# A change to a kernel

A Trainium2 kernel in raw Bass. Each change is traced through the code before it is run; then its result is given, and at the end why.

## The inputs

From the reference program:

~~~python
D_MODEL = 1024
BATCH = 1
SEQ = 256
DEPTH = 1
D_MIX = D_MODEL
N_GROUPS = 4
GROUP_W = D_MIX // N_GROUPS
A_HEADS = 4
A_QK_DIM = GROUP_W // A_HEADS // 2
A_V_DIM = 2 * A_QK_DIM
B_HEADS = 4
B_HEAD_DIM = GROUP_W // B_HEADS
MOBA_BLOCK = 256
MOBA_TOPK = 3
C_HEADS = 4
C_V_DIM = GROUP_W // C_HEADS
C_K_DIM = C_V_DIM // 2
GLA_RANK = 16
GLA_TAU = 16.0
GLA_CHUNK = 64
D_WIDTH = GROUP_W
D_BLOCKS = 4
D_BLOCK_DIM = D_WIDTH // D_BLOCKS
CONV_W = 4
LRU_C = 8.0
N_EXPERTS = 32
TOP_K = 4
D_FF = D_MODEL
SWIGLU_ALPHA = 1.702
SWIGLU_LIMIT = 7.0
MOE_BLOCK = 128
Q_BLOCK = 128
EPS = 1e-6
A_Q = A_HEADS * 2 * A_QK_DIM
A_K = A_HEADS * 2 * A_QK_DIM
A_V = A_HEADS * A_V_DIM
B_Q = GROUP_W
B_K = GROUP_W
B_V = GROUP_W
C_Q = C_HEADS * C_K_DIM
C_K = C_HEADS * C_K_DIM
C_V = C_HEADS * C_V_DIM
C_G = GLA_RANK
C_R = C_HEADS * C_V_DIM
D_X = D_WIDTH
D_G = D_WIDTH
D_IN = A_Q + A_K + A_V + B_Q + B_K + B_V + C_Q + C_K + C_V + C_G + C_R + D_X + D_G
DEPTH_2 = 2
SSD_EXPAND = 2
def setup_inputs(seed=0):
    out = dict(first_inputs(seed))
    for name, value in second_inputs(seed + 1).items():
        if name != "x":
            out[name + "_2"] = value
    return out
def setup_inputs(seed=0):
    import zlib
    import numpy as np
    out = dict(_drawn_inputs(seed))
    spreads = {}
    factors = {'a_q_gain': 4.051,
     'a_k_gain': 4.673,
     'a_lam_k1': 3.68,
     'a_lam_q2': 200.0,
     'a_out_gain': 3.04,
     'b_q_gain': 8.0,
     'b_k_gain': 8.0,
     'c_b_g': 3.78,
     'c_out_gain': 4.027,
     'd_conv_b': 2.675,
     'd_b_a': 30.257,
     'd_b_x': 8.0,
     'router_b': 2.974,
     'exp_b_up': 8.0,
     'exp_b_down': 8.0,
     'ffn1_post_g_2': 3.593,
     'mix_post_g_2': 2.726,
     'ssd_d_2': 4.616,
     'ssd_norm_g_2': 3.051,
     's5_lambda_re_2': 64.0,
     's5_lambda_im_2': 24.496,
     's5_b_re_2': 34.368,
     's5_b_im_2': 35.064,
     's5_c_re_2': 34.488,
     's5_c_im_2': 34.488,
     's5_log_step_2': 25.68,
     'ffn2_pre_g_2': 4.119,
     'ffn2_post_g_2': 16.505}
    for name, (base, spread) in spreads.items():
        noise = np.random.default_rng([zlib.crc32(name.encode()), seed]).standard_normal(out[name].shape)
        drawn = base * np.exp(spread * noise) if base else spread * noise
        out[name] = __import__('jax').numpy.asarray(drawn.astype(out[name].dtype))
    for name, factor in factors.items():
        out[name] = (out[name] * factor).astype(out[name].dtype)
    return out
~~~

## The kernel

This version passes the check below. Parts that the changes do not touch are left out, as marked.

~~~python
from contextlib import ExitStack
import concourse.bass as bass
from concourse import mybir
P = 128
D = 1024
TOK = 256
TT = TOK // P
KT = D // P
W = 256
SLOTS = 6
TILES12 = 12 // SLOTS
NE = 32
TOPK = 4
BT = 64
OVER = 16
NB = NE + OVER
ESLOTS = 6
# ... lines 18 to 43 left out
NV1 = _n
# ... lines 45 to 50 left out
NV2 = _n
NV2A = V2["conv_w"]
def build(nc, a, out, upto=99):
    ctx = ExitStack()
    with ctx:
        def sb(name, shape, dt=F32):
            return ctx.enter_context(nc.sbuf_tensor(name, shape, dt))
        sems = {}
        def sem(name):
            if name not in sems:
                sems[name] = ctx.enter_context(nc.semaphore(name))
            return sems[name]
# ... lines 63 to 65 left out
        ffn_buf = sb("ffn_buf", [P, 2048])
        hidden = ffn_buf[:, 0:1024].rearrange("p (a b c) -> p a b c", b=2, c=W)
        gated = ffn_buf[:, 1024:2048].rearrange("p (a b c) -> p a b c", b=2, c=W)
        post_gain = sb("post_gain", [P, D])
        ident = sb("ident", [P, P])
# ... lines 71 to 78 left out
        itmp = sb("itmp", [P, P + 4 + NB], I32)
        vec1 = sb("vec1", [P, NV1])
        vec2 = sb("vec2", [P, NV2])
        small = sb("small", [P, 256])
        AW = 21568 + 12288
        with nc.sbuf_tensor("arena", [P, AW], F32) as arena:
            pass
        with ExitStack() as second:
            def alias(name, n, dt=F32):
                return second.enter_context(nc.sbuf_tensor(name, [P, n], dt))
# ... lines 89 to 103 left out
        def view(at, *shape, of=arena):
            n = 1
            for s in shape:
                n *= s
            assert at + n <= of.shape[1], (at, shape)
            v = of[:, at:at + n]
            if len(shape) == 2:
                v = v.rearrange("p (a b) -> p a b", b=shape[1])
            elif len(shape) == 3:
                v = v.rearrange("p (a b c) -> p a b c", b=shape[1], c=shape[2])
            return v
        def col(t, c):
            return t[:, c:c + 1]
        def bank(b, *shape):
            v = ps[:, b, :]
            n = 1
            for s in shape:
                n *= s
            v = v[:, 0:n]
            if len(shape) == 2:
                v = v.rearrange("p (a b) -> p a b", b=shape[1])
            elif len(shape) == 3:
                v = v.rearrange("p (a b c) -> p a b c", b=shape[1], c=shape[2])
            return v
        uT = view(0, KT, TOK)
        mean32 = view(33728, P)
        w_ready = [sem(f"w_ready{s}") for s in range(SLOTS)]
        w_used = sem("w_used")
        def load_tile(sp, T, rnd, src, by_rows=False):
# ... lines 133 to 135 left out
            sp.wait_ge(w_used, number + 1)
            sp.sem_inc(sem("slots_taken"), 1)
            if by_rows:
                dst = ring[:, s, :].rearrange("p (j n) -> p j n", n=D)
                src = src.rearrange("(j p) n -> p j n", p=P)
            else:
                dst = ring[:, s, :].rearrange("p (k n) -> p k n", n=W)
                src = src.rearrange("(k p) n -> p k n", p=P)
            sp.dma_start(dst, src).then_inc(w_ready[s], 16)
        def load_slot(sp, T, rnd, src, width=None):
            s = T % SLOTS
            rounds = rnd + T // SLOTS
            sp.wait_ge(w_used, rounds * SLOTS + s + 1)
            sp.sem_inc(sem("slots_taken"), 1)
            dst = ring[:, s, :] if width is None else ring[:, s, :].rearrange("p (j n) -> p j n", n=width)
            sp.dma_start(dst, src).then_inc(w_ready[s], 16)
# ... lines 152 to 160 stand in the diff
            sp.sem_inc(w_ready[s], 16)
        def landed(pe, T, rnd):
            pe.wait_ge(w_ready[T % SLOTS], (rnd + T // SLOTS + 1) * 16)
        def multiplied(eng, T, rnd):
            eng.wait_ge(w_used, (rnd + T // SLOTS + 1) * SLOTS + T % SLOTS + 1)
# ... lines 166 to 172 left out
        T_WOUT1 = T_ADA2 + 16
        T_MOE = T_WOUT1 + 4
# ... lines 175 to 203 left out
        def sp_program(sp):
            sp.sem_inc(w_used, SLOTS)
# ... lines 206 to 220 left out
                T += 1
            if upto < 2:
# ... lines 223 to 247 stand in the diff
            with sp.Fori(0, nl) as li:
                r = li * ROUNDS + (blocks - NE)
# ... lines 250 to 282 left out
        def pre_norm_act(act):
# ... lines 284 to 287 left out
            nc.scalar.activation(ss[:, 2:4], ss[:, 0:2], ACT.Sqrt, bias=eps, scale=1.0 / D).then_inc(
# ... lines 289 to 302 left out
        def post_norm_act(act, half, p, done):
            bias, scale = (eps_half, 4.0 / D) if half else (eps, 1.0 / D)
            for t in range(TT):
# ... lines 306 to 311 left out
                nc.scalar.activation(ss[:, 2 + t:3 + t], ss[:, t:t + 1], ACT.Sqrt, bias=bias, scale=scale).then_inc(
# ... lines 313 to 323 left out
        def rms_act(act, n):
            for t in range(TT):
# ... lines 326 to 331 left out
                nc.scalar.activation(ss[:, 2 + t:3 + t], ss[:, t:t + 1], ACT.Sqrt, bias=eps, scale=1.0 / D).then_inc(
# ... lines 333 to 351 left out
        def mix_u_act(act, n, gain, shift=None):
            for k in (2, 3, 6, 7):
                src = turned(act, n, k)
                nc.scalar.activation(uT[:, k, :], src, ACT.Identity, bias=shift(k) if shift else zero,
                                     scale=gain(k)).then_inc(sem("u_bank57"), 1)
# ... lines 357 to 366 left out
        def feature_tile(pe, T, rnd, b, rhs, part=None, strip=None):
# ... lines 368 to 377 left out
            return ins.then_inc(w_used, 1)
# ... lines 379 to 383 left out
        def split_upper(act, li, s, T, rnd):
# ... lines 385 to 387 left out
            nc.scalar.activation(MWH[s % 2], ring[:, T % SLOTS, :], ACT.Copy).then_inc(sem("split_upper"), 1)
        def split_lower(dve, li, s, T):
            dve.wait_ge(sem("split_upper"), li * NSPLIT + s + 1)
            nc.vector.tensor_tensor(MWL[s % 2], ring[:, T % SLOTS, :], MWH[s % 2].bitcast(F32),
                                    ALU.subtract).then_inc(w_used, 1)
        def split_feature_tile(pe, s, T, rnd, b, uh, ul, part=None):
# ... lines 394 to 418 left out
        def token_tile(pe, T, rnd, outs, lhs):
# ... lines 420 to 425 left out
            return ins.then_inc(w_used, 1)
        def constants(pool):
# ... lines 428 to 437 left out
            g.affine_select(out=ident[:], in_=ident[:], compare_op=ALU.not_equal, fill=1.0, base=0,
                            pattern=[[-1, P]], channel_multiplier=1)
            g.affine_select(out=mask_qk[:], in_=mask_qk[:], compare_op=ALU.is_ge, fill=NEG, base=0,
                            pattern=[[-1, P]], channel_multiplier=1)
            g.affine_select(out=tri[:, 0:P], in_=tri[:, 0:P], compare_op=ALU.is_ge, fill=0.0, base=0,
                            pattern=[[1, P]], channel_multiplier=-1)
# ... lines 444 to 452 left out
                pool.drain()
# ... lines 454 to 459 stand in the diff
            nc.vector.tensor_scalar(itmp[:, P + 1:P + 2], itmp[:, P:P + 1], 4, None, ALU.arith_shift_right)
            dve.drain()
            nc.vector.tensor_scalar(itmp[:, P + 1:P + 2], itmp[:, P + 1:P + 2], 1, None, ALU.bitwise_and)
# ... lines 463 to 466 left out
        stage = view(20480, P)
# ... lines 468 to 476 left out
        WT = view(11776, 8, 384)
# ... lines 478 to 490 stand in the diff
            cnt = 0
            def rows(name, src, n):
                nonlocal cnt
                dma(stage[V1[name]:V1[name] + n, :], src).then_inc(s, 16)
# ... lines 495 to 505 left out
            for name, n in (("a_q_gain", 32), ("a_k_gain", 32), ("b_q_gain", 64), ("b_k_gain", 64),
                            ("a_out_gain", 64), ("c_out_gain", 64)):
                for j in range(P // n):
                    r = V1[name]
                    dma(stage[r:r + 1, j * n:(j + 1) * n], a[name]).then_inc(s, 16)
# ... lines 511 to 523 left out
            dma(router, a["router_w"][0].rearrange("(k p) n -> p k n", p=P)).then_inc(s, 16)
            dma(routb, bcast(a["router_b"])).then_inc(s, 16)
# ... lines 526 to 537 left out
            nc.vector.memset(small[:, 254:255], 0.0).then_inc(sem("stage_used"), 1)
            nc.vector.memset(one, 1.0).then_inc(sem("zeroed"), 1)
# ... lines 540 to 547 stand in the diff
            nc.vector.tensor_tensor(mod_cols(0, 0, 16).rearrange("p (q c) -> p q c", c=4), ps[:, 0:4, 0:4],
                                    vec1[:, b:b + 16].rearrange("p (q c) -> p q c", c=4), ALU.add)
            mod_gain(dve, 0)
        def mod_gain(dve, half):
            dve.drain()
            g = V1[("norm1_g", "norm2_g")[half]]
            nc.vector.scalar_tensor_tensor(out=mod_cols(half, 8), in0=mod_cols(half, 8), scalar=1.0,
                                           in1=vec1[:, g:g + 8], op0=ALU.add, op1=ALU.mult).then_inc(
# ... lines 556 to 572 left out
        def mod_slice(pe, T, b, k):
# ... lines 574 to 578 left out
            ins.then_inc(w_used, 1)
# ... lines 580 to 598 left out
        def mod_pe(pe):
            pe.sem_inc(sem("tile_mm"), 1)
            pe.wait_ge(sem("cond_ready"), 1)
            for k in range(KT):
                mod_slice(pe, T_ADA + k, 0, k)
                if k == 5:
# ... lines 605 to 613 stand in the diff
        NF = len(WIN1_FEATURE)
        NCK = TOK // 64
# ... lines 616 to 687 left out
        def gla_out_pe(pe):
# ... lines 689 to 704 left out
            pe.sem_inc(e_used, ESLOTS - FREE_SLOTS)
# ... lines 706 to 761 left out
            ins.then_inc(sem("heads_out_raw"), 1)
        def v_token(dve, n, b, j):
# ... lines 764 to 770 stand in the diff
            act.drain()
            nc.scalar.activation(clam[:, 2:4], clam[:, 2:4], ACT.Ln, bias=one).then_inc(sem("lru_outputs"), 1)
# ... lines 773 to 791 left out
            nc.scalar.activation(E, E, ACT.Exp).then_inc(sem("decay_exps"), 1)
            act.wait_ge(sem("lam_sums"), 1)
            nc.scalar.activation(lam[:, 0:2], lam[:, 0:2], ACT.Exp).then_inc(sem("qk_rms"), 1)
            act.wait_ge(sem("lru_inputs"), 1)
            nc.scalar.activation(OC2, RG[:, 0, :, :], ACT.Tanh, scale=-1.0)
            nc.scalar.activation(OC, RG[:, 0, :, :], ACT.Exp).then_inc(sem("lru_outputs"), 1)
# ... lines 798 to 899 left out
        def attention_dve(dve):
            def read(r):
# ... lines 902 to 914 left out
                scale = (32 if r < 2 else 64) ** -0.5
# ... lines 916 to 959 left out
        def attention_act(act):
            for r in range(3):
                S, nmx, sums = S_of[r % 2], nmx_of[r % 2], sums_of[r % 2]
                act.wait_ge(sem("row_max"), r + 1)
                scale = (32 if r < 2 else 64) ** -0.5
                for q, c in ((0, slice(0, P)), (1, slice(P, 384))):
                    for i in range(4):
                        j = 4 * q + i
                        ins = nc.scalar.activation(S[:, i, c], S[:, i, c], ACT.Exp, bias=nmx[:, j:j + 1],
                                                   scale=scale, accum_out=sums[:, j:j + 1])
# ... lines 970 to 1055 left out
        def wout1_pe(pe):
# ... lines 1057 to 1069 left out
            ins.then_inc(w_used, 1)
            for n in range(1, 4):
# ... lines 1072 to 1079 left out
                ins.then_inc(w_used, 1)
# ... lines 1081 to 1087 left out
        def wout1_dve(dve):
            for t in range(TT):
                if t:
                    multiplied(dve, T_WOUT1 + 3, 0)
                else:
                    dve.wait_ge(sem("y_half"), 1)
                nc.vector.tensor_tensor(xn[:, t, :], y_ps[:, t, :], gmod[:, 0, :], ALU.mult)
# ... lines 1095 to 1108 stand in the diff
            pool.wait_ge(sem("x_new"), 2)
            by_half = a["exp_b_up"][0].rearrange("e (g h n) -> h e g n", g=2, h=2)
            for q in range(4):
                pool.dma_start(b_rows[32 * q:32 * q + 32], by_half[q // 2]).then_inc(sem("moe_small_in"), 16)
            pool.dma_start(b_down[0:NE, :], a["exp_b_down"][0]).then_inc(sem("moe_small_in"), 16)
        MOE_SMALL_IN = 16 * 5
        def blocks_of(eng):
            eng.wait_ge(sem("blocks"), 1)
            return eng.value_load(itmp[0:1, P + 3:P + 4], min_val=NE, max_val=NB)
        def router_pe(pe):
            for t in range(TT):
                for k in range(KT):
                    if t == 0:
                        u_strip(pe, 1, k)
                    ins = nc.tensor.matmul(bank(1, TT, NE)[:, t, :], uT[:, k, t * P:(t + 1) * P], router[:, k, :],
                                           start=(k == 0), stop=(k == KT - 1))
            ins.then_inc(sem("router_mm"), 1)
            for t in range(TT):
# ... lines 1127 to 1133 stand in the diff
            nc.tensor.matmul(o[:, 0, :], tri[:, 0:P], m[:, 0, :], start=True, stop=True)
            nc.tensor.matmul(o[:, 1, :], tri[:, P:2 * P], m[:, 0, :], start=True, stop=False)
            nc.tensor.matmul(o[:, 1, :], tri[:, 0:P], m[:, 1, :], start=False, stop=True)
            nc.tensor.matmul(o[:, 2, :], tri[:, P:2 * P], m[:, 0, :], start=True, stop=False)
            nc.tensor.matmul(o[:, 2, :], tri[:, P:2 * P], m[:, 1, :], start=False, stop=True).then_inc(
                sem("router_mm"), 1)
# ... lines 1140 to 1142 left out
            ins.then_inc(sem("router_mm"), 1)
            pe.wait_ge(sem("router_step"), 4)
            pe.wait_ge(sem("moe_small_in"), MOE_SMALL_IN)
            for t in range(TT):
                for h in range(2):
                    nc.tensor.matmul(ps[:, 2 * t + h, :], gT[0:NE, t * P:(t + 1) * P],
                                     b_down[0:NE, 512 * h:512 * h + 512], start=True, stop=False,
                                     skip_group_check=True)
# ... lines 1151 to 1157 stand in the diff
            nc.vector.memset(halves, 0.0)
            nc.vector.memset(rank[:, :, NE:], -1.0)
# ... lines 1160 to 1166 stand in the diff
            for h in range(2):
                nc.vector.memset(halves[64 * h:64 * h + 64, 64 * h:64 * h + 64], 1.0)
            nc.vector.tensor_copy(lane, itmp[:, P + 2:P + 3])
            dve.drain()
            nc.vector.tensor_scalar(owner[:, 0:NE], iota_t[:, 0:NE], lane, None, ALU.is_equal)
            dve.wait_ge(sem("moe_small_in"), MOE_SMALL_IN)
            nc.vector.tensor_copy(b_parts, b_rows)
            dve.drain()
# ... lines 1175 to 1180 stand in the diff
            for t in range(TT):
                nc.vector.max(m8[:, t, :], L[:, t, :])
# ... lines 1183 to 1200 left out
            nc.vector.tensor_tensor(R[:, 1, :, :], R[:, 1, :, :], R[:, 2, :, :], ALU.add).then_inc(
# ... lines 1202 to 1206 left out
            nc.vector.tensor_reduce(rs[:, :, 1:2], gates, AX, ALU.add)
            dve.drain()
            nc.vector.reciprocal(rs[:, :, 2:3], rs[:, :, 1:2])
            dve.drain()
# ... lines 1211 to 1217 stand in the diff
            nc.vector.tensor_scalar(more[:, 0, :], o[:, TT, :], float(BT), None, ALU.is_gt)
            for k in (1, 2):
                nc.vector.tensor_scalar(more[:, k, :], o[:, TT, :], float((k + 1) * BT), None, ALU.is_gt)
# ... lines 1221 to 1224 left out
            nc.vector.tensor_tensor(more[:, 0, :], more[:, 0, :], more[:, 2, :], ALU.add)
            dve.drain()
            nc.vector.tensor_tensor_scan(more[:, 1, :], R[:, 4, 0, :], more[:, 0, :], 0.0, ALU.mult, ALU.add)
            dve.drain()
# ... lines 1229 to 1235 stand in the diff
            each = iota_t[:, 0:OVER].unsqueeze(2).to_broadcast([P, OVER, NE])
            nc.vector.tensor_tensor(past, until, each, ALU.is_le)
# ... lines 1238 to 1250 left out
            nc.vector.tensor_scalar(of[:, 2, :], of[:, 2, :], float(BT), None, ALU.mult).then_inc(sem("blocks"), 1)
# ... lines 1252 to 1262 left out
        def passes_mm(out_, wh, wl, xh, xl, w_is_lhs, start, stop, skip):
            for n, (w_, x_) in enumerate(((wh, xh), (wh, xl), (wl, xh))):
                ins = nc.tensor.matmul(out_, w_ if w_is_lhs else x_, x_ if w_is_lhs else w_,
# ... lines 1266 to 1286 stand in the diff
            def pick():
                for k in range(KT):
# ... lines 1289 to 1292 left out
            def up_slice(w, k):
                for g, b in ((0, B_GATE), (1, B_LIN)):
                    for h in range(2):
                        cs = slice(D * g + HALF * h, D * g + HALF * h + HALF)
                        ins = nc.tensor.matmul(ps[BT * h:BT * h + BT, b, :], xe[:, k, :], w[:, cs], start=False,
                                               stop=(k == KT - 1), skip_group_check=True)
                    if k == KT - 1 and g == 0:
                        ins.then_inc(sem("expert_up"), 1)
                return ins
# ... lines 1302 to 1314 left out
                return ins
            blocks = blocks_of(pe)
# ... lines 1317 to 1323 stand in the diff
                    nc.tensor.matmul(bank((B_GATE, B_LIN)[g], HALF), pick_bias, b_parts[:, g, :], start=True, stop=False,
# ... lines 1325 to 1332 stand in the diff
                        up_slice(ring[:, T % SLOTS, :], k).then_inc(w_used, 1)
                pe.wait_ge(sem("sel_g_ready"), b + 1)
# ... lines 1335 to 1340 left out
                pe.wait_ge(sem("y_copied"), b + 1)
# ... lines 1342 to 1348 stand in the diff
                pe.wait_ge(sem("picked_read"), b + 2)
                for c in range(4):
# ... lines 1351 to 1356 stand in the diff
            return blocks - NE
        def experts_act(act):
            def copy_picked(count):
                act.wait_ge(sem("picked"), count)
                nc.scalar.activation(xe, bank(B_PICK, KT, BT), ACT.Copy).then_inc(sem("picked_read"), 1)
            blocks = blocks_of(act)
            copy_picked(1)
            with act.Fori(0, blocks) as b:
                act.wait_ge(sem("expert_gate"), b + 1)
                nc.scalar.activation(X_sig, X_gate, ACT.Sigmoid, scale=1.702).then_inc(sem("expert_sigmoid"), 1)
                copy_picked(b + 2)
                act.wait_ge(sem("hidden_turned"), b + 1)
                nc.scalar.activation(hidden_t.rearrange("p c h n -> p (c h n)"), bank(B_GATE, HALF), ACT.Copy).then_inc(
                    sem("hidden_t"), 1)
                act.wait_ge(sem("put_mm"), b + 1)
                nc.scalar.activation(scat, bank(B_TURN, TOK), ACT.Copy).then_inc(sem("scat_ready"), 1)
                multiplied(act, T_MOE + SLOTS - 1, b)
                nc.scalar.activation(y_sb, bank(B_PICK, HALF), ACT.Copy).then_inc(sem("y_copied"), 1)
            return blocks - NE
        def experts_dve(dve):
# ... lines 1377 to 1382 left out
            def choose_bias(b):
                v.tensor_scalar(pick_bias, halves, owner[:, b], None, ALU.mult).then_inc(sem("bias_ready"), 1)
            blocks = blocks_of(dve)
            dve.sem_inc(sem("sel_g_turned"), 1)
            choose(slice(0, 1))
            choose_bias(slice(0, 1))
            overflow_dve(dve)
            with dve.Fori(0, blocks) as b:
                dve.wait_ge(sem("picked"), b + 1)
                choose(bass.ds(b + 1, 1))
# ... lines 1393 to 1399 left out
                v.tensor_scalar(X_gate, bank(B_GATE, HALF), 7.0, None, ALU.min).then_inc(sem("expert_gate"), 1)
                multiplied(dve, T_MOE + KT - ESLOTS - 1, b)
                v.tensor_scalar(X_lin, bank(B_LIN, HALF), 7.0, -7.0, ALU.min, ALU.max)
                dve.drain()
# ... lines 1404 to 1410 stand in the diff
        Xtok = view(29760, TT, 2 * D)
# ... lines 1412 to 1417 left out
        stage_b = view(20608, P)
# ... lines 1419 to 1423 left out
        step = small[:, 144:176]
# ... lines 1425 to 1438 left out
        def layer_loads(pool, li):
# ... lines 1440 to 1442 left out
            pool.sem_inc(sem("slots_taken"), 1)
# ... lines 1444 to 1450 left out
            dma(stage_b[0:96, :], a["ssd_conv_w_2"][li].rearrange("k (r p) -> (k r) p", p=P)).then_inc(s, 16)
            dma(stage_b[96:128, :], a["s5_lambda_im_2"][li].rearrange("(j g) n -> j (g n)", g=2)).then_inc(s, 16)
            at = 0
            for name in ("ssd_dt_bias_2", "ssd_a_log_2", "ssd_d_2", "s5_log_step_2"):
                n = a[name].shape[1]
                dma(stage_c[:, at:at + n], bcast(a[name][bass.ds(li, 1), :])).then_inc(s, 16)
# ... lines 1457 to 1459 left out
            pool.sem_inc(sem("slots_taken"), 1)
# ... lines 1461 to 1474 left out
        def post_gain_load(pool, p, src):
            if not isinstance(p, int):
                pool.wait_ge(sem("x_new"), p + 3)
                pool.sem_inc(sem("slots_taken"), 1)
            pool.dma_start(post_gain[:], bcast(src)).then_inc(sem("post_gain_in"), 16)
# ... lines 1480 to 1490 stand in the diff
            for g in range(2):
# ... lines 1492 to 1499 left out
        def layer_start_act(act, li):
            act.wait_ge(sem("stage_in"), (li + 1) * STAGE_IN)
            nc.scalar.activation(a_neg, stage_c[:, 32:64], ACT.Exp).then_inc(sem("a_exp"), 1)
# ... lines 1503 to 1520 left out
        def ffn_down_pe(pe, T, T0, rnd, count, par, last):
            multiplied(pe, T, rnd)
            pe.wait_ge(sem("hidden_parts"), count)
# ... lines 1524 to 1563 left out
        def ffn_first_upper(act, T0, r):
            landed(act, T0, r)
            nc.scalar.activation(WH[0], ring[:, T0 % SLOTS, :], ACT.Copy).then_inc(sem("tile_upper"), 1)
        def ffn_first_lower(dve, T0, r, nf):
            dve.wait_ge(sem("tile_upper"), nf * NT + 1)
            nc.vector.tensor_tensor(WL[0], ring[:, T0 % SLOTS, :], WH[0].bitcast(F32), ALU.subtract).then_inc(w_used, 1)
# ... lines 1570 to 1599 left out
        def ffn_dve(dve, T0, r, nf, n, gain, extra=None):
            v = nc.vector
            def lower(idx, count, T):
                dve.wait_ge(sem("tile_upper"), nf * NT + count + 1)
                v.tensor_tensor(WL[idx % 3], ring[:, T % SLOTS, :], WH[idx % 3].bitcast(F32), ALU.subtract
                                ).then_inc(w_used, 1)
# ... lines 1606 to 1631 left out
        TURN = 6.283185
# ... lines 1633 to 1651 left out
        lam_re = vec2[:, V2["lam_re"]:V2["lam_re"] + 32]
# ... lines 1653 to 1658 left out
        def s5_params_dve(dve, li):
            v = nc.vector
            dve.wait_ge(sem("s5_in"), (li + 1) * S5_IN)
            for k in range(2):
# ... lines 1663 to 1681 stand in the diff
            v.tensor_scalar(c_cos, c_half, -2.0, 1.0, ALU.mult, ALU.add)
            dve.drain()
            v.tensor_tensor(c_fr, c_tanh, c_cos, ALU.mult)
# ... lines 1685 to 1691 stand in the diff
            v.tensor_tensor(c_t2, lam_im, lam_im, ALU.mult)
            dve.drain()
            v.tensor_tensor(c_t1, c_t1, c_t2, ALU.add)
# ... lines 1695 to 1713 left out
            def blocks(m):
# ... lines 1715 to 1733 left out
            v.tensor_tensor(blocks(pair_C[0]), t4[0], t4[1], ALU.add)
            v.tensor_tensor(blocks(pair_C[1]), t4[2], t4[3], ALU.subtract)
# ... lines 1736 to 1748 stand in the diff
            s5_u(act, r, 1)
            s5_u(act, r, 2)
# ... lines 1751 to 1759 left out
        def s5_turned(act, li, i, dst):
            for k in range(4):
                act.wait_ge(sem("s5_turned"), li * 13 + 4 * i + k + 1)
                ins = nc.scalar.activation(dst[k // 2][:, 4 * (k % 2):4 * (k % 2) + 4, :], bank(4 + k, 4, P), ACT.Copy,
                                           scale=-1.0 if i == 0 and k >= 2 else 1.0)
# ... lines 1765 to 1862 left out
        def s5_angles(dve, li, g, t):
# ... lines 1864 to 1874 left out
        def s5_dve(dve, li):
# ... lines 1876 to 1922 left out
        def s5_tables(act, li, g):
# ... lines 1924 to 1930 stand in the diff
            nc.scalar.activation(sin_t[k], phase, ACT.Sin, scale=TURN)
            for o in range(4):
                mag = tile_cols(c_t4, g)[:, o, :].unsqueeze(2).to_broadcast([P, 2, TC])
# ... lines 1934 to 1938 left out
            nc.scalar.activation(cos_t[k], cos_t[k], ACT.Copy, bias=1.0, scale=-2.0).then_inc(
                sem("s5_tables"), 1)
        def s5_act(act, li, r):
# ... lines 1942 to 2146 left out
        def ssd_dve(dve, li, r):
# ... lines 2148 to 2176 left out
            def scale(g):
# ... lines 2178 to 2241 left out
        def ssd_act(act, li, r):
# ... lines 2243 to 2255 left out
            for u in range(8):
# ... lines 2257 to 2266 left out
                nc.scalar.activation(M, M, ACT.Exp, scale=-1.0).then_inc(sem("decayed"), 1)
# ... lines 2268 to 2296 left out
        block = ctx.enter_context(nc.Block())
# ... lines 2298 to 2317 left out
        def _(act):
# ... lines 2319 to 2331 left out
            if upto >= 3:
                for li in range(LAYERS):
                    r = li * ROUNDS + extra
                    def gains(name):
                        return lambda k: col(vec2, V2[name] + k)
                    if li == 0:
# ... lines 2338 to 2344 stand in the diff
                    rms_act(act, li * 3 + 3)
                    mix_u_act(act, li * 3 + 3, gains("mix_pre_g"))
# ... lines 2347 to 2360 left out
        def _(dve):
# ... lines 2362 to 2372 left out
            if upto >= 2:
                rms_dve(dve, 1)
                mix_u_dve(dve, 1, lambda k: col(modc, 24 + k), lambda k: col(modc, 16 + k))
                router_dve(dve)
                extra = experts_dve(dve)
                dve.wait_ge(sem("moe_out"), 1)
                moe_residual_dve(dve)
            if upto >= 3:
                for li in range(LAYERS):
# ... lines 2382 to 2401 left out
        def _(pe):
# ... lines 2403 to 2410 left out
            if upto >= 3:
                with pe.Fori(0, LAYERS) as li:
# ... lines 2413 to 2423 left out
                    for n in range(NPAD):
                        landed(pe, L_PAD + n, r)
                        multiplied(pe, L_PAD + n - 1, r)
                        pe.sem_inc(w_used, 1)
# ... lines 2428 to 2441 left out
~~~

## The check

Each version is built for the chip and then run in the instruction-level simulator with its race detector on. The run must end, and the outputs must be finite and agree with the reference within bounds. A version can fail by a data race, a semaphore race, a deadlock, NaN or inf, wrong values, a read of memory that it has not written, or a refusal by the build. The simulator fills memory that was never written with NaN and refuses most reads of bytes that still belong to an earlier tile.

## Change 1, to the kernel above

~~~diff
--- before.py
+++ after.py
@@ -152,9 +152,13 @@
         EAT = 21440
         e_ready = [sem(f"e_ready{s}") for s in range(ESLOTS)]
         e_used = sem("e_used")
+        o_ready = [sem(f"o_ready{s}") for s in range(ESLOTS)]
         FREE_SLOTS = 4
+        PAIRS = NE // 2 - 1
         def eslot(k):
             return view(EAT + 2048 * k, 2048)
+        def oslot(k):
+            return ffn_buf[:] if k == 5 else view(8192 + 2048 * k, 2048)
         def skip_tile(sp, T, rnd):
             s = T % SLOTS
             sp.wait_ge(w_used, (rnd + T // SLOTS) * SLOTS + s + 1)
@@ -223,25 +227,39 @@
                 return
             up = a["exp_w_up"].rearrange("a e k n -> (a e) k n")
             dn = a["exp_w_down"].rearrange("a e k n -> (a e) k n")
-            def block_loads(b, e):
-                for k in range(KT):
-                    if k < ESLOTS:
-                        sp.wait_ge(e_used, b * ESLOTS + k + 1)
-                        sp.sem_inc(sem("slots_taken"), 1)
-                        sp.dma_start(eslot(k), up[e, k * P:(k + 1) * P, :]).then_inc(e_ready[k], 16)
+            def up_loads(count, e, odd):
+                for k in range(ESLOTS):
+                    if count is None:
+                        sp.wait_ge(w_used, (T_WOUT1 + 3) // SLOTS * SLOTS + SLOTS + (T_WOUT1 + 3) % SLOTS + 1)
                     else:
-                        load_slot(sp, T_MOE + k - ESLOTS, b, up[e, k * P:(k + 1) * P, :])
+                        sp.wait_ge(e_used, count + k + 1)
+                    sp.sem_inc(sem("slots_taken"), 1)
+                    dst, landed_at = (oslot(k), o_ready[k]) if odd else (eslot(k), e_ready[k])
+                    sp.dma_start(dst, up[e, k * P:(k + 1) * P, :]).then_inc(landed_at, 16)
+            def late_loads(b, e):
+                for k in range(ESLOTS, KT):
+                    load_slot(sp, T_MOE + k - ESLOTS, b, up[e, k * P:(k + 1) * P, :])
                 for c in range(4):
                     rows = dn[e].rearrange("(h c p) n -> c p h n", h=2, c=4)[c]
                     load_slot(sp, T_MOE + KT - ESLOTS + c, b, rows, D)
             sp.sem_inc(e_used, FREE_SLOTS)
-            with sp.Fori(0, NE) as b:
-                block_loads(b, b)
+            up_loads(0, 0, False)
+            late_loads(0, 0)
+            up_loads(None, 1, True)
+            with sp.Fori(0, PAIRS - 1) as i:
+                up_loads(i * (2 * ESLOTS) + ESLOTS, i * 2 + 2, False)
+                late_loads(i * 2 + 1, i * 2 + 1)
+                up_loads(i * (2 * ESLOTS) + 2 * ESLOTS, i * 2 + 3, True)
+                late_loads(i * 2 + 2, i * 2 + 2)
+            up_loads((NE - 3) * ESLOTS, NE - 2, False)
+            late_loads(NE - 3, NE - 3)
+            late_loads(NE - 2, NE - 2)
             blocks = blocks_of(sp)
             sp.wait_ge(sem("blocks"), 2)
-            with sp.If(blocks > NE):
-                with sp.Fori(NE, blocks) as b:
-                    block_loads(b, sp.value_load(itmp[0:1, bass.ds(b + (P + 4), 1)], min_val=0, max_val=NE - 1))
+            with sp.Fori(NE - 1, blocks) as b:
+                e = sp.value_load(itmp[0:1, bass.ds(b + (P + 4), 1)], min_val=0, max_val=NE - 1)
+                up_loads(b * ESLOTS, e, False)
+                late_loads(b, e)
             if upto < 3:
                 return
             nl = LAYERS
@@ -454,6 +472,7 @@
             g.memset(reset64[:].rearrange("p (c t) -> p c t", t=64)[:, :, 0:1], 0.0)
             g.iota(itmp[:, 0:P], pattern=[[1, P]], base=0, channel_multiplier=0)
             g.iota(itmp[:, P:P + 1], pattern=[[0, 1]], base=0, channel_multiplier=1)
+            g.iota(itmp[:, P + 3 + NE:P + 4 + NE], pattern=[[0, 1]], base=NE - 1, channel_multiplier=0)
             pool.drain()
             g.tensor_copy(iota_t[:], itmp[:, 0:P]).then_inc(sem("consts"), 1)
         def glmask_dve(dve):
@@ -478,13 +497,12 @@
         S_of = (view(6144, 4, 384), view(14848, 4, 384))
         yT = view(16384, KT, TOK)
         hid_flat = ffn_buf[:, 0:1024]
-        gat_flat = ffn_buf[:, 1024:2048]
         wg2 = hid_flat[:, 0:128]
         wcg = hid_flat[:, 128:256].rearrange("p (k n) -> p k n", n=16)
         wbd = hid_flat[:, 256:768].rearrange("p (w t n) -> p w t n", w=2, t=2)
         lamv = hid_flat[:, 768:896].rearrange("p (a b) -> p a b", b=32)
-        router = gat_flat[:, 0:256].rearrange("p (k n) -> p k n", n=NE)
-        routb = gat_flat[:, 256:288]
+        router = view(20992, KT, NE)
+        routb = view(21248, NE)
         def small_loads_1(pool):
             dma = pool.dma_start
             s = sem("vec1_in")
@@ -540,8 +558,8 @@
         def mod_cols(half, k, n=8):
             return modc[:, 16 * half + k:16 * half + k + n]
         def mod_first_dve(dve):
-            dve.wait_ge(sem("vec1_turned"), 1)
-            nc.vector.tensor_copy(vec1[:, 0:NV1], bank(1, P)[:, 0:NV1]).then_inc(sem("vec1_copied"), 1)
+            dve.wait_ge(sem("vec_turned"), 1)
+            nc.vector.tensor_copy(vec1[:, 0:NV1], bank(1, P)[:, 0:NV1]).then_inc(sem("vec_copied"), 1)
             dve.drain()
             b = V1["sh0"]
             dve.wait_ge(sem("mod_turned"), 1)
@@ -605,9 +623,9 @@
                     pe.wait_ge(sem("consts"), 1)
                     rms_pe(pe, 0)
             pe.wait_ge(sem("vec1_in"), VEC1_IN)
-            nc.tensor.transpose(bank(1, P), stage, ident[:]).then_inc(sem("vec1_turned"), 1)
+            nc.tensor.transpose(bank(1, P), stage, ident[:]).then_inc(sem("vec_turned"), 1)
             pe.wait_ge(sem("mod_rows"), 1)
-            pe.wait_ge(sem("vec1_copied"), 1)
+            pe.wait_ge(sem("vec_copied"), 1)
             mod_turn(pe, 0, 0, 0, 16).then_inc(sem("mod_turned"), 1)
         col1 = {n: vec1[:, V1[n]:V1[n] + 1] for n in V1}
         glow = view(20608, TOK)
@@ -764,7 +782,7 @@
             multiplied(dve, T_WIN1 + NF + n, 0)
             nc.vector.tensor_copy(V_tok[:, j, :, :], bank(b, 2, W)).then_inc(sem("v_tok"), 1)
         def win1_act(act):
-            act.wait_ge(sem("vec1_copied"), 1)
+            act.wait_ge(sem("vec_copied"), 1)
             nc.scalar.activation(clam[:, 0:2], lamc, ACT.Abs)
             act.drain()
             nc.scalar.activation(clam[:, 2:4], clam[:, 0:2], ACT.Exp, scale=-1.0)
@@ -1095,14 +1113,14 @@
                 dve.drain()
                 nc.vector.tensor_tensor(x[:, t, :], x[:, t, :], xn[:, t, :], ALU.add).then_inc(
                     sem(("x_half", "x_new")[t]), 1)
-        b_down = view(13312, D)
-        b_rows = view(12288, 2, 512)
+        b_down = post_gain
+        b_rows = view(18432, 2, 512)
         b_parts = u_upper[:, 0:1024].rearrange("p (g n) -> p g n", g=2)
         pick_bias = u_upper[:, 1024:1152]
-        L = view(14336, TT, NE)
-        R = view(14400, 5, TT, NE)
-        gates = view(14720, TT, NE)
-        gT = view(14848, TOK)
+        L = view(3200, TT, NE)
+        R = view(3264, 5, TT, NE)
+        gates = view(3584, TT, NE)
+        gT = view(3648, TOK)
         m8 = small[:, 100:116].rearrange("p (t n) -> p t n", t=2)
         rs = small[:, 116:124].rearrange("p (t n) -> p t n", t=2)
         def moe_small_loads(pool):
@@ -1127,7 +1145,7 @@
                 for k in range(KT):
                     ins = nc.tensor.transpose(bank(4 + 2 * t + k // 4, 4, P)[:, k % 4, :],
                                               uT[:, k, t * P:(t + 1) * P], ident[:])
-            ins.then_inc(sem("h_turned"), 1)
+            ins.then_inc(sem("router_mm"), 1)
             pe.wait_ge(sem("router_step"), 2)
             m = R[:, 1, :, :]
             o = bank(3, TT + 1, NE)
@@ -1151,7 +1169,7 @@
         def router_act(act):
             act.wait_ge(sem("router_step"), 1)
             nc.scalar.activation(R[:, 0, :, :], R[:, 0, :, :], ACT.Exp).then_inc(sem("h_rows"), 1)
-            act.wait_ge(sem("h_turned"), 1)
+            act.wait_ge(sem("router_mm"), 2)
             nc.scalar.activation(xn.rearrange("p a b -> p (a b)"), ps[:, 4:8, :].rearrange("p a b -> p (a b)"),
                                  ACT.Copy).then_inc(sem("h_rows"), 1)
         def router_dve(dve):
@@ -1160,7 +1178,6 @@
             nc.vector.memset(gate[:, :, NE:], 0.0)
             nc.vector.memset(owner[:, NB:], 0.0)
             nc.vector.memset(scat, 0.0)
-            nc.vector.memset(y_sb, 0.0).then_inc(sem("y_copied"), 1)
             nc.vector.memset(small[:, 248:249], 0.0).then_inc(sem("scat_ready"), 1)
             nc.vector.tensor_scalar(itmp[:, P + 2:P + 3], itmp[:, P:P + 1], NE - 1, None, ALU.bitwise_and)
             dve.drain()
@@ -1175,6 +1192,7 @@
             for h in range(2):
                 lo = slice(64 * h + 32, 64 * h + 64)
                 nc.vector.tensor_tensor(b_parts[lo], b_rows[lo], b_parts[lo].bitcast(F32), ALU.subtract)
+            nc.vector.memset(y_sb, 0.0).then_inc(sem("y_copied"), 1)
             dve.wait_ge(sem("router_mm"), 1)
             nc.vector.tensor_tensor(L, bank(1, TT, NE), routb.unsqueeze(1).to_broadcast([P, TT, NE]), ALU.add)
             dve.drain()
@@ -1211,7 +1229,7 @@
             nc.vector.tensor_tensor(gates, gates, rs[:, :, 2:3].to_broadcast([P, TT, NE]), ALU.mult).then_inc(
                 sem("router_step"), 1)
             dve.drain()
-            dve.wait_ge(sem("router_mm"), 2)
+            dve.wait_ge(sem("router_mm"), 3)
             o = bank(3, TT + 1, NE)
             nc.vector.tensor_tensor(rank[:, :, 0:NE], o[:, 0:TT, :], R[:, 1, :, :], ALU.mult)
             nc.vector.tensor_copy(gate[:, :, 0:NE], gates)
@@ -1229,7 +1247,7 @@
             nc.vector.tensor_scalar(more[:, 3, 0:1], more[:, 1, NE - 1:NE], float(NE), None, ALU.add)
             dve.drain()
             nc.vector.tensor_copy(itmp[:, P + 3:P + 4], more[:, 3, 0:1]).then_inc(sem("blocks"), 1)
-            dve.wait_ge(sem("router_mm"), 3)
+            dve.wait_ge(sem("router_mm"), 4)
             nc.vector.tensor_copy(gT[0:NE, :], bank(2, TOK)[0:NE, :]).then_inc(sem("router_step"), 1)
         def overflow_dve(dve):
             until = more[:, 1, :].unsqueeze(1).to_broadcast([P, OVER, NE])
@@ -1266,21 +1284,21 @@
                                        start=start and n == 0, stop=stop and n == 2, skip_group_check=skip)
             return ins
         HALF = 512
-        xe = view(6144, KT, BT)
-        sel = view(6656, TT, BT)
-        sel_g = view(6784, TT, 2, BT)
-        scat = view(7040, TOK)
-        y_sb = view(7296, HALF)
-        hidden_t = view(7808, 4, 2, BT)
-        X_gate, X_sig, X_lin, X_out = (view(8320 + HALF * k, HALF) for k in range(4))
-        rank = view(10368, TT, NB + 2)
-        gate = view(10468, TT, NB + 2)
-        owner = view(10568, NB + 2)
-        halves = view(10624, P)
-        past = view(10752, OVER, NE)
-        part = view(11264, OVER, NE)
-        more = view(11776, 4, NE)
-        of = view(11904, 4, OVER)
+        X_gate, X_lin, X_sig = (view(HALF * k, HALF) for k in range(3))
+        hidden_t = view(2 * HALF, 4, 2, BT)
+        xe = view(3 * HALF, KT, BT)
+        rank = view(6144, TT, NB + 2)
+        gate = view(6244, TT, NB + 2)
+        owner = view(6344, NB + 2)
+        halves = view(6400, P)
+        past = view(6528, OVER, NE)
+        part = view(7040, OVER, NE)
+        more = view(7552, 4, NE)
+        of = view(7680, 4, OVER)
+        sel = view(7744, TT, BT)
+        scat = view(7872, TOK)
+        y_sb = view(18432, HALF)
+        sel_g = view(18944, TT, 2, BT)
         lane = small[:, 124:125]
         B_GATE, B_LIN, B_PICK, B_TURN = 4, 5, 6, 7
         def experts_pe(pe):
@@ -1317,7 +1335,7 @@
             pe.wait_ge(sem("h_rows"), 2)
             pe.wait_ge(sem("sel_ready"), 1)
             pick()
-            with pe.Fori(0, blocks) as b:
+            def block(b, loads, odd):
                 pe.wait_ge(sem("picked_read"), b + 1)
                 pe.wait_ge(sem("bias_ready"), b + 1)
                 for g in range(2):
@@ -1325,8 +1343,8 @@
                                      skip_group_check=True)
                 for k in range(KT):
                     if k < ESLOTS:
-                        pe.wait_ge(e_ready[k], (b + 1) * 16)
-                        up_slice(eslot(k), k).then_inc(e_used, 1)
+                        pe.wait_ge(o_ready[k] if odd else e_ready[k], loads * 16)
+                        up_slice(oslot(k) if odd else eslot(k), k).then_inc(e_used, 1)
                     else:
                         T = T_MOE + k - ESLOTS
                         landed(pe, T, b)
@@ -1342,7 +1360,7 @@
                 pick()
                 pe.wait_ge(sem("expert_hidden"), b + 1)
                 for c in range(4):
-                    ins = nc.tensor.transpose(bank(B_GATE, 4, P)[:, c, :], X_out[:, c * P:(c + 1) * P], ident[:])
+                    ins = nc.tensor.transpose(bank(B_GATE, 4, P)[:, c, :], X_lin[:, c * P:(c + 1) * P], ident[:])
                 ins.then_inc(sem("hidden_turned"), 1)
                 put_back(False).then_inc(sem("put_mm"), 1)
                 pe.wait_ge(sem("hidden_t"), b + 1)
@@ -1351,6 +1369,11 @@
                     T = T_MOE + KT - ESLOTS + c
                     landed(pe, T, b)
                     down_slice(wrows(T), c).then_inc(w_used, 1)
+            with pe.Fori(0, PAIRS) as i:
+                block(i * 2, i + 1, False)
+                block(i * 2 + 1, i + 1, True)
+            with pe.Fori(NE - 2, blocks) as b:
+                block(b, b - (NE - 3 - PAIRS), False)
             pe.wait_ge(sem("y_copied"), blocks + 1)
             pe.wait_ge(sem("scat_ready"), blocks + 1)
             put_back(True).then_inc(sem("moe_out"), 1)
@@ -1404,7 +1427,7 @@
                 v.scalar_tensor_tensor(out=X_lin, in0=X_lin, scalar=1.0, in1=X_gate, op0=ALU.add, op1=ALU.mult)
                 dve.drain()
                 dve.wait_ge(sem("expert_sigmoid"), b + 1)
-                v.tensor_tensor(X_out, X_lin, X_sig, ALU.mult).then_inc(sem("expert_hidden"), 1)
+                v.tensor_tensor(X_lin, X_lin, X_sig, ALU.mult).then_inc(sem("expert_hidden"), 1)
                 choose_bias(bass.ds(b + 1, 1))
             return blocks - NE
         u5 = view(2048, KT, 2, TC)
@@ -1480,11 +1503,11 @@
         def layer_start_pe(pe, li):
             pe.wait_ge(sem("stage_in"), (li + 1) * STAGE_IN)
             nc.tensor.transpose(bank(6, P)[:, 0:NV2A], stage_a[0:NV2A, :], ident[0:NV2A, 0:NV2A])
-            nc.tensor.transpose(bank(7, P), stage_b, ident[:]).then_inc(sem("vec2_turned"), 1)
+            nc.tensor.transpose(bank(7, P), stage_b, ident[:]).then_inc(sem("vec_turned"), 1)
         def layer_start_dve(dve, li):
-            dve.wait_ge(sem("vec2_turned"), li + 1)
+            dve.wait_ge(sem("vec_turned"), li + 2)
             nc.vector.tensor_copy(vec2[:, 0:NV2A], bank(6, P)[:, 0:NV2A])
-            nc.vector.tensor_copy(vec2[:, NV2A:NV2], bank(7, P)).then_inc(sem("vec2_ready"), 1)
+            nc.vector.tensor_copy(vec2[:, NV2A:NV2], bank(7, P)).then_inc(sem("vec_copied"), 1)
         def layer_vectors_dve(dve, li):
             dve.wait_ge(sem("stage_in"), (li + 1) * STAGE_IN)
             nc.vector.tensor_copy(dt_bias, stage_c[:, 0:32])
@@ -1663,19 +1686,19 @@
                 ins = v.tensor_tensor(C_nat[k], C_nat[k],
                                       glmask[:].unsqueeze(1).unsqueeze(3).to_broadcast([P, 8, 2, 64]), ALU.mult)
             ins.then_inc(sem("s5_mats"), 1)
-            v.tensor_scalar(c_re, lam_re, -1e-4, None, ALU.min).then_inc(sem("s5_re"), 1)
-            dve.drain()
-            dve.wait_ge(sem("s5_step"), li + 1)
+            v.tensor_scalar(c_re, lam_re, -1e-4, None, ALU.min).then_inc(sem("s5_dve"), 1)
+            dve.drain()
+            dve.wait_ge(sem("s5_act"), li * 2 + 1)
             v.tensor_tensor(c_a, c_re, step, ALU.mult)
             v.tensor_tensor(c_th, lam_im, step, ALU.mult)
             dve.drain()
             v.tensor_scalar(c_t1, c_th, 1.0 / (2.0 * 3.141592653589793), None, ALU.mult)
             dve.drain()
             turns(dve, c_th, c_t1)
-            v.tensor_scalar(c_t2, c_th, 2.0, None, ALU.mult).then_inc(sem("s5_angles"), 1)
+            v.tensor_scalar(c_t2, c_th, 2.0, None, ALU.mult).then_inc(sem("s5_dve"), 1)
             dve.drain()
             turns(dve, c_t3, c_t2)
-            dve.wait_ge(sem("s5_trig"), li + 1)
+            dve.wait_ge(sem("s5_act"), li * 2 + 2)
             v.tensor_tensor(c_half, c_half, c_half, ALU.mult)
             v.scalar_tensor_tensor(out=c_tanh, in0=c_mag, scalar=1.0, in1=c_tanh, op0=ALU.add, op1=ALU.mult)
             dve.drain()
@@ -1685,7 +1708,7 @@
             v.tensor_tensor(c_fi, c_mag, c_sin, ALU.mult)
             v.tensor_tensor(c_ki, c_mag, c_sin, ALU.mult)
             v.tensor_tensor(c_kr, c_mag, c_cos, ALU.mult)
-            v.tensor_tensor(c_t4, c_mag, c_mag, ALU.mult).then_inc(sem("s5_decay"), 1)
+            v.tensor_tensor(c_t4, c_mag, c_mag, ALU.mult).then_inc(sem("s5_dve"), 1)
             dve.drain()
             v.scalar_tensor_tensor(out=c_fr, in0=c_half, scalar=-2.0, in1=c_fr, op0=ALU.mult, op1=ALU.add)
             v.tensor_tensor(c_t1, c_re, c_re, ALU.mult)
@@ -1736,13 +1759,13 @@
             dve.drain()
         B_pair = [w.rearrange("p o q t -> p (o q t)").rearrange("p (a b) -> p a b", b=32) for w in work[4:6]]
         def s5_params_act(act, li, r):
-            act.wait_ge(sem("s5_re"), li + 1)
-            nc.scalar.activation(step, step, ACT.Exp).then_inc(sem("s5_step"), 1)
-            act.wait_ge(sem("s5_angles"), li + 1)
+            act.wait_ge(sem("s5_dve"), li * 3 + 1)
+            nc.scalar.activation(step, step, ACT.Exp).then_inc(sem("s5_act"), 1)
+            act.wait_ge(sem("s5_dve"), li * 3 + 2)
             nc.scalar.activation(c_mag, c_a, ACT.Exp)
             nc.scalar.activation(c_tanh, c_a, ACT.Tanh, scale=0.5)
             nc.scalar.activation(c_half, c_th, ACT.Sin, scale=TURN / 2)
-            nc.scalar.activation(c_sin, c_th, ACT.Sin, scale=TURN).then_inc(sem("s5_trig"), 1)
+            nc.scalar.activation(c_sin, c_th, ACT.Sin, scale=TURN).then_inc(sem("s5_act"), 1)
             s5_u(act, r, 0)
             s5_turned(act, li, 0, C_T)
             s5_tables(act, li, 0)
@@ -1924,7 +1947,7 @@
             k = g % 2
             act.wait_ge(sem("s5_phase"), li * 4 + g + 1)
             if g == 0:
-                act.wait_ge(sem("s5_decay"), li + 1)
+                act.wait_ge(sem("s5_dve"), li * 3 + 3)
             if g > 1:
                 act.wait_ge(sem("s5_states"), li * UNITS + g - 1)
             nc.scalar.activation(cos_t[k], phase, ACT.Sin, scale=TURN / 2)
@@ -2338,7 +2361,7 @@
                         ffn_first_upper(act, L_FFN1, r)
                     load_sqrt()
                     rms_act(act, li * 3 + 2)
-                    act.wait_ge(sem("vec2_ready"), li + 1)
+                    act.wait_ge(sem("vec_copied"), li + 2)
                     ffn_act(act, L_FFN1, r, li * 2, li * 3 + 2, gains("ffn1_pre_g"), lambda: layer_start_act(act, li))
                     load_sqrt()
                     post_norm_act(act, True, li * 3, lambda: act.wait_ge(sem("tile_mm"), (li * 2 + 1) * NT + 1))
~~~

### Trace

1. Hunks in order.
- SP set-up: six `o_ready` semaphores, `PAIRS = 15`, `oslot(k)` at arena 8192+2048k (k=5 is `ffn_buf`).
- SP loads: `block_loads` becomes `up_loads` and `late_loads`, software pipelined.
- `constants`: an iota of 31 at `itmp` column P+35.
- `router`, `routb` go to arena 20992 and 21248.
- `vec1_*`/`vec2_*` merge into `vec_turned`, `vec_copied`.
- `b_down` becomes `post_gain`; `b_rows` goes to 18432; L, R, gates, gT go to 3200..3904.
- `h_turned` merges into `router_mm`; waits become 1, 2, 3, 4.
- `y_sb` memset moves later.
- The expert buffers are laid out anew; `X_out` is folded into `X_lin`.
- PE: `block(b, loads, odd)`, a pair loop, then a tail loop.
- Five s5 semaphores become `s5_dve` and `s5_act`.

2. Does each `e_used` threshold protect the right buffer? SP adds 4 and PE adds `ESLOTS - FREE_SLOTS` = 2, so the base is 6. After slice k of block b the count is 6+6b+k+1. In the SP loop at i=0, block 2 waits 6+k+1, which is block 0 slice k, the previous user of `eslot(k)`. Block 3 waits 12+k+1: block 1 slice k, previous user of `oslot(k)`. At i=7, block 16 waits 90+k+1, block 14's count; block 17 waits 96+k+1, block 15's. At i=13, block 28 waits 162+k+1 (block 26) and block 29 waits 168+k+1 (block 27). Block 30 waits 29*6+k+1 = 174+k+1, block 28's. Block 31 waits 186+k+1, block 30's. All exact.

3. Do the PE load counts agree? `block(i * 2, i + 1, False)` gives e loads 1..15 for blocks 0..28, and odd blocks give o loads 1..15. The tail uses `b - (NE - 3 - PAIRS)` = b-14: block 30 waits for load 16, block 31 for 17. SP has issued 15 e loads through block 28, then the 16th for 30 and the 17th for 31. One load per slot is outstanding, since the next waits for PE to read the former, so an early completion cannot fill the count.

4. Can SP and PE block each other? In loop i, SP waits for slices of block 2i; the late tiles of 2i were issued earlier. It then issues `late_loads(2i+1)`, waits for the first six slices of 2i+1, loads 2i+3, and issues `late_loads(2i+2)`. The six slices need only loads already issued. At the end, late 29 waits for block 28 tiles and late 30 for block 29 tiles. `blocks` is waited for only after that, and DVE raises it independently. Each block takes 2+4=6 ring tiles, one round, in increasing order. No cycle.

5. Block 1's first load: `(T_WOUT1 + 3) // SLOTS * SLOTS + SLOTS + ... + 1` is exactly what `multiplied(eng, T_WOUT1 + 3, 0)` waits for. `yT` (16384..18432), read by those matmuls, is then free. WT ends at 14848 and S at 16384, both inputs to earlier stages. `ffn_buf` held the small weights; the router weights, still needed, have left it. The old code already overwrote most of 8192..15104 here, so `gmod` cannot live there. Other early users of the new range are in omitted lines.

6. Block 31's expert: SP's tail reads column `b + (P + 4)` = P+35 at b=31. The iota writes P+3+32 = P+35 with base 31. Pool's drain and `consts` precede, and SP waits `blocks` 2. `itmp` has P+4+48 columns, so it is in range.

7. Layout overlaps. rank 6144..6244, gate to 6344, owner to 6394, halves 6400..6528, past to 7040, part to 7552, more to 7680, of to 7744, sel to 7872, scat to 8128. All lie below 8192. `eslot(5)` ends at 33728, where `mean32` begins; router and routb end at 21280, below 21440.

8. `X_sig` at `HALF * 2` and `hidden_t` at 2*HALF share 1024..1536. Is that ordered? ACT writes X_sig; DVE's product reads it and increments `expert_hidden`; PE turns after that; ACT writes `hidden_t` after `hidden_turned`. ACT then waits `multiplied(act, T_MOE + SLOTS - 1, b)`, after PE's last reader, before the next X_sig. Closed. X_lin is read by PE transposes; DVE rewrites it only after `multiplied(dve, T_MOE + KT - ESLOTS - 1, b)` of the next block, later in PE's order. The Trainium skill's TensorE page says matmuls complete in program order.

9. X buffers and `xe` now cover `uT` (0..2048). Its last PE reads are the router's matmuls and transposes. `xe` is written after `picked` and X_gate after `expert_up`, both later PE instructions. Closed.

10. `y_sb` lies on `b_rows`. The DMA is awaited by `MOE_SMALL_IN`, DVE's copy and subtraction read it, and the memset follows on the same queue: only a write after read, in an engine the skill's TensorE page calls strict FIFO. Its `y_copied` increment still comes before any ACT increment, because ACT's first needs block 0's down slices, which follow PE's wait for 1. `sel_g` at 18944..19200 is also written by DVE after those reads.

11. Merged semaphores. `router_mm` is raised by PE alone: logits 1, turns 2, counts 3, gT 4; the waits 1, 2, 3, 4 match. `vec_turned` and `vec_copied` reach li+2 in layer li, one PE source and one DVE source. `s5_dve` rises three per layer and is awaited at li*3+1, 2, 3; `s5_act` rises two, awaited at li*2+1 and +2. Names removed: six; names added beyond the merges: six `o_ready`. The total is unchanged.

12. `b_down = post_gain` (1024 columns wide). Who else writes it? `post_gain_load` waits `sem("x_new"), p + 3` when p is a register. For p=0 that is 3; the MoE small loads wait for 2, so the third is the MoE residual, after PE has read `b_down`. With an integer p there is no wait. A call of that form for layer 0 near the MoE would collide with `b_down`, but the calls stand in omitted lines, so this stays open.

13. `router` and `routb` at 20992..21280 are filled early and read after wout1. Printed neighbours `glow` (20608..20864), `stage` (20480..20608) and `stage_b` (20608..20736) miss it. Other tenants of 20864..21440 are omitted. L, R, gates and gT at 3200..3904 are written by DVE after `router_mm` 1; prior tenants there are also unseen, but they belong to stages before the router.

14. Weighing: counts, thresholds, aliases and merged semaphores all close. The riskiest new access is block 1's odd load over dead mixer buffers, closed by the wout1 `w_used` wait; next is the `post_gain` reuse, closed by `x_new` p+3 for register p. The remaining risk is a race on `post_gain` or on the moved router weights through unseen lines. The forecast is a pass.

Verdict before the run: it passes the check (chance of passing: 70 in 100).

### Result

The version failed with a data race.

~~~text
RaceCondition: Single-core race (core 0)
WRITE(arena) without proper synchronization with prior op READ(arena) which is DVE instruction #180, but this WRITE is only synchronized with DVE instructions through #179.
Prior Instruction I-4194 : DVE TensorTensor out=[dt.float32r@u_upper_set+65536:[[2048, 32], [1, 1024]]] in=[dt.float32@arena_set+1101824:[[33856, 32], [1, 1024]], dt.float32@u_upper_set+65536:[[2048, 32], [1, 1024]]] op=AluOpType.subtract 
Current Instruction I-4196 : DVE Memset out=[dt.float32@arena_set+18432:[[33856, 128], [1, 512]]] mode=Const constant=0  update:S[y_copied]++1
~~~

## Trying a fix

The READ is DVE instruction #180, I-4194, a `subtract` with an arena input at 1101824 = 32*33856 + 18432: `b_rows` on partitions 32 to 63, the h=0 pass of the `lo` loop. The WRITE is I-4196, `nc.vector.memset(y_sb, 0.0)`, 512 columns from 18432 on all partitions. The change put `y_sb` on the first half of `b_rows` and moved the memset directly behind that loop. The last `dve.drain()` stands before the loop, so synchronization reaches only #179. Step 10 took queue order to be enough for this write after read; the check does not. The h=1 subtraction is exposed likewise. A repair that keeps the aliasing must complete both subtractions before the memset. A drain there keeps the aliasing and the `y_copied` order. `sel_g`, also on `b_rows`, is written only after later printed drains.

~~~diff
--- before.py
+++ after.py
@@ -1193,4 +1193,5 @@
                 lo = slice(64 * h + 32, 64 * h + 64)
                 nc.vector.tensor_tensor(b_parts[lo], b_rows[lo], b_parts[lo].bitcast(F32), ALU.subtract)
+            dve.drain()
             nc.vector.memset(y_sb, 0.0).then_inc(sem("y_copied"), 1)
             dve.wait_ge(sem("router_mm"), 1)
~~~

The drain completes both subtractions before the memset writes, so the reported pair and its h=1 twin are ordered. No semaphore count, address or buffer size changes, and the drain waits for no other engine, so it adds no deadlock. What may still show is a fault that this early stop hid: `post_gain` as `b_down`, or the moved router weights, both touched by left-out lines. The printed thresholds close, so a pass is likelier. Chance of passing: 80 in 100.

The patched version failed with a data race.

~~~text
RaceCondition: Single-core race (core 0)
WRITE(arena) without proper synchronization with prior op READ(arena) which is DVE instruction #609, but this WRITE is only synchronized with DVE instructions through #608.
Prior Instruction I-4363 : DVE TensorScalarPtr out=[dt.float32r@u_upper_set+1024:[[2048, 128], [1, 128]]] in=[dt.float32@arena_set+6400:[[33856, 128], [1, 128]], dt.float32@arena_set:R[DVE_tmp_4368][[33856, 128], [1, 1]]] op0=AluOpType.mult reverse0=False op1=AluOpType.bypass reverse1=False apply_transpose=False is_tensor_scalar_addr=False is_scalar_tensor_tensor=False is_tensor_tensor_scan=False negate_second_output=False  update:S[bias_ready]++1
[cut]
~~~

### A second try, on top of the first

The first fault is gone; another that it hid now shows. DVE instruction #609, I-4363, is `choose_bias`: it reads `halves` at 6400 and an `owner` column held in a register, so it is the loop's call. The WRITE's line is cut. #608 is likely the product just before it, which raises `expert_hidden`. PE waits for that count, then releases ACT and, later, `moe_out`. After the last block nobody waits for the last `bias_ready`, so a writer released through PE is ordered only to #608. The change moved `halves` from 10624 to 6400 and `owner` to 6344, likely into a buffer of the next stage. The repair tried here puts that read under `expert_hidden`. Issuing `choose_bias` before the product covers every writer released so, whichever engine it is.

~~~diff
--- before.py
+++ after.py
@@ -1429,6 +1429,6 @@
                 dve.drain()
                 dve.wait_ge(sem("expert_sigmoid"), b + 1)
+                choose_bias(bass.ds(b + 1, 1))
                 v.tensor_tensor(X_lin, X_lin, X_sig, ALU.mult).then_inc(sem("expert_hidden"), 1)
-                choose_bias(bass.ds(b + 1, 1))
             return blocks - NE
         u5 = view(2048, KT, 2, TC)
~~~

The increment of `expert_hidden` now stands behind the last read of `halves` and `owner`, so PE's wait and all that follows it covers that read. Rewriting `pick_bias` stays safe: the sigmoid that DVE waits for follows block b's gate matmuls, issued after both bias matmuls. No count changes, and no new wait can deadlock. The cut WRITE and left-out buffers of the next stage remain the risk, with another hidden race possible. Chance of passing: 77 in 100.

The patched version passed the check.

The run confirms that the drain and the new order leave no race the check reports; the patched version was not run on a chip. It does not show which write met the read, and #608 as the product is inferred from the printed order. Both reported races are gone and the new layout stays. By the model given below, the drain only quiets the check; the new order puts the loop's read under an increment that PE waits for. PE's work behind `expert_hidden` now follows `choose_bias` in every block, though in the printed lines only the last call lacked a wait.

## Why change 1 failed

The rule for the first race comes from its message: in this check, a Vector write over bytes that an earlier Vector instruction read needs a drain or a wait, and queue order does not count. Before the change `y_sb` at 7296 and `b_rows` at 12288 were disjoint.

The rule for the second: an increment on a compute instruction vouches for that instruction and the compute instructions issued before it on that engine, not for one issued after. DVE raises `bias_ready` once more than PE's blocks wait for, so the last raise orders nothing in the printed lines. The old addresses of `halves` and `owner` likely had no such early writer.

For the first race, on a chip only the checker objects, by the Trainium skill's Vector page. Its held model starts an instruction after all earlier Vector ones finish if its output's start quadrant differs from the last. The h=1 subtract (quadrant 3 after 1) and the memset (quadrant 0 after 3) are both held. The page calls this a model; not run.

The trace in hindsight. Step 10 found the first pair and closed it with "only a write after read, in an engine the skill's TensorE page calls strict FIFO". The printed code puts `dve.drain()` between dependent Vector instructions throughout, even straight before these subtracts. Step 14 then ranked cross-engine reuse as the riskiest and omitted this pair; its claim that the aliases all close was false.

Step 7 compared the new buffers only with one another and with a few fixed neighbours. It did not ask who writes 6144..8128 after the experts, nor which increment covers the loop's last read of `halves` and `owner`.

Step 5 also argued badly. Later overwriting by the old code does not show that `gmod` lies elsewhere, since block 1's loads wait only for the last wout1 tile while `wout1_dve` still reads `gmod`. Step 11's six removed names hold as the net of the merges: ten names go, and four merged names and six `o_ready` come.

To carry over. When a change makes two buffers share bytes, look for a drain or wait between the last Vector read of the old one and the first write of the new one, by any engine; for this check, Vector queue order does not close a write after read, and an increment does not cover a read issued after it.
